# A change to a kernel

A Trainium2 kernel in raw Bass. Each change is traced through the code before it is run; then its result is given, and at the end why.

## The inputs

From the reference program:

~~~python
D_MODEL = 1024
BATCH = 1
SEQ = 128
DEPTH = 2
DEC_BATCH = 1
DEC_SEQ = 512
PAST_LEN = 128
GRID_W = 64
H_A = 4
D_A = 64
H_B = 4
D_B = 128
CONV_K = 5
CHUNK = 64
H_C = 4
D_C = 128
WIN_R = 8
WIN_C = 16
N_EXPERTS = 16
D_EXPERT = 1024
EC_FACTOR = 2
Q_BLOCK = 128
ROPE_BASE = 10000.0
EPS = 1e-6
NEG = -1e30
W_A = H_A * 2 * D_A
W_B = H_B * D_B
W_C = H_C * D_C
SPLIT_SIZES = (W_A, W_A, W_A,
               W_B, W_B, W_B, W_B,
               2 * H_B, 2 * H_B,
               W_C, W_C, W_C,
               D_MODEL, D_MODEL, D_MODEL)
D_IN = 3 * W_A + 4 * W_B + 4 * H_B + 3 * W_C + 3 * D_MODEL
kernel_name = 'hybrid_diffusion_prefix_trunk_step'
_drawn_inputs = setup_inputs
def setup_inputs(seed: int = 0) -> dict:
    key = jax.random.key(seed)
    keys = iter(jax.random.split(key, 40))
    def nrm(shape, scale):
        return jax.random.normal(next(keys), shape, jnp.float32) * scale
    D = D_MODEL
    dt = jnp.exp(jax.random.uniform(next(keys), (DEPTH, 2, H_B), jnp.float32, math.log(1e-3), math.log(1e-1)))
    return {
        'x_prompt': nrm((BATCH, SEQ, D), 1.0),
        'x_sample': nrm((DEC_BATCH, DEC_SEQ, D), 1.0),
        'c': nrm((DEC_BATCH, D), 1.0),
        'cache_diff_k': nrm((DEC_BATCH, DEPTH, PAST_LEN, H_A, 2 * D_A), 1.0),
        'cache_diff_v': nrm((DEC_BATCH, DEPTH, PAST_LEN, H_A, 2 * D_A), 1.0),
        'cache_na_k': nrm((DEC_BATCH, DEPTH, PAST_LEN, H_C, D_C), 1.0),
        'cache_na_v': nrm((DEC_BATCH, DEPTH, PAST_LEN, H_C, D_C), 1.0),
        'state_delta': nrm((DEC_BATCH, DEPTH, 2, H_B, D_B, D_B), 0.1),
        'c_ctx': nrm((D,), 1.0),
        'w_ada': nrm((DEPTH, D, 6 * D), 0.5 * D ** -0.5),
        'b_ada': nrm((DEPTH, 6 * D), 0.02),
        'g_norm1': 1.0 + nrm((DEPTH, D), 0.02),
        'g_norm2': 1.0 + nrm((DEPTH, D), 0.02),
        'w_in': nrm((DEPTH, D, D_IN), D ** -0.5),
        'conv_w': nrm((DEPTH, CONV_K, 3 * W_B), CONV_K ** -0.5),
        'a_log': jnp.log(jax.random.uniform(next(keys), (DEPTH, 2, H_B), jnp.float32, 1.0, 16.0)),
        'dt_bias': jnp.log(jnp.expm1(dt)),
        'g_onorm': 1.0 + nrm((DEPTH, D_B), 0.02),
        'lam_qk': nrm((DEPTH, 4, D_A), 0.1),
        'g_subln': 1.0 + nrm((DEPTH, 2 * D_A), 0.02),
        'rpb': nrm((DEPTH, H_C, 2 * WIN_R - 1, 2 * WIN_C - 1), 0.1),
        'w_br_a': nrm((DEPTH, W_A, D), W_A ** -0.5),
        'w_br_b': nrm((DEPTH, W_B, D), W_B ** -0.5),
        'w_br_c': nrm((DEPTH, W_C, D), W_C ** -0.5),
        'w_out': nrm((DEPTH, D, D), D ** -0.5),
        'w_router': nrm((DEPTH, D, N_EXPERTS), D ** -0.5),
        'w_e_gate': nrm((DEPTH, N_EXPERTS, D, D_EXPERT), D ** -0.5),
        'w_e_up': nrm((DEPTH, N_EXPERTS, D, D_EXPERT), D ** -0.5),
        'w_e_down': nrm((DEPTH, N_EXPERTS, D_EXPERT, D), D_EXPERT ** -0.5),
        'g_final': 1.0 + nrm((D,), 0.02),
    }
def setup_inputs(seed=0):
    import zlib
    import numpy as np
    out = dict(_drawn_inputs(seed))
    spreads = {}
    factors = {'cache_na_k': 3.719,
     'cache_na_v': 3.182,
     'state_delta': 3.342,
     'g_norm2': 6.615,
     'g_onorm': 8.0,
     'g_subln': 8.0,
     'rpb': 64.0,
     'g_final': 8.555}
    for name, (base, spread) in spreads.items():
        noise = np.random.default_rng([zlib.crc32(name.encode()), seed]).standard_normal(out[name].shape)
        drawn = base * np.exp(spread * noise) if base else spread * noise
        out[name] = __import__('jax').numpy.asarray(drawn.astype(out[name].dtype))
    for name, factor in factors.items():
        out[name] = (out[name] * factor).astype(out[name].dtype)
    return out
~~~

## The kernel

This version passes the check below. Parts that the changes do not touch are left out, as marked.

~~~python
import math
from contextlib import ExitStack
import numpy as np
import concourse.bass as bass
from concourse import mybir
F32 = mybir.dt.float32
ALU = mybir.AluOpType
ACT = mybir.ActivationFunctionType
AX = mybir.AxisListType.X
P = 128
D = 1024
KD = D // P
DEPTH = 2
TS, TP = 512, 128
T = TS + TP
NT = T // P
NTS = TS // P
H = 4
BR = H * P
NE, DE = 16, 1024
SLS = 2 * TS // NE
SLP = 2 * TP // NE
SL = SLS + SLP
NPAIR = NE // 2
SLOTP = 32
NPT = NE * SLOTP // P
GRID_W = 64
GROWS = TS // GRID_W
WIN_R, WIN_C = 8, 16
CONV = 5
EPS = 1e-6
NEG = -1e30
RING = 3
PADW = T + 8
SEG = dict(qa=0, ka=512, va=1024, qb=1536, kb=2048, vb=2560, zb=3072, ab=3584,
           qc=3600, kc=4112, vc=4624, ga=5136, gb=6160, gc=7184)
V_BADA, V_G1, V_G2, V_CONV, V_GO, V_GS = 0, 48, 56, 64, 124, 125
V_ROWS = 126
UNITS_OF = dict(ada=1, fm=5, tm=5, br=5)
FILL = []
# ... lines 41 to 47 left out
SPILLED = [_f for _f in FILL if _f[0] not in ("ada", "fold")]
PLAN = [("ada", a) for a in range(4)] + [("qb", 0), ("kb", 0), ("vb", 0), ("zb", 0)]
PLAN += [_f for _f in FILL if _f[0] != "fold"]
PLAN += [("br" + b, i) for b in "abc" for i in (0, 1)] + [("wo", 0), ("wo", 1)]
def kind_of(name):
    return "ada" if name == "ada" else "tm" if name in ("va", "vc") else "br" if name.startswith("br") else "fm"
CHUNK_AT, UNIT_AT = {}, {}
# ... lines 55 to 58 left out
PRE_CHUNKS, PRE_UNITS = len(PLAN), _u
LAYER_UNITS = PRE_UNITS
MOE = []
# ... lines 62 to 68 left out
MOE_AT = {_m: _q for _q, _m in enumerate(MOE)}
NMOE = len(MOE)
LAYER_CHUNKS = PRE_CHUNKS + NMOE
FIRST_UNITS = KD + 2
SIDE_SLOTS = [(_e, _w) for _e in range(NE + 1) for _w in "dmu" if (_e < NE if _w == "u" else _e)]
PASSES = [range(0, 4), range(4, 6), range(6, 8)]
SIDE_WORK = []
# ... lines 76 to 85 left out
SIDE = [_s for _s in SIDE]
SIDE_NO = {_w: _i for _i, (_s, _w) in enumerate(SIDE)}
NGATHER = 3 * KD
XADDS = 10 + len(PASSES) * KD + 2
def side_at(slot):
    return [w for s, w in SIDE if s == slot]
def side_before(e):
    return sum(1 for s, w in SIDE if s != "rest" and s[0] < e)
assert PRE_CHUNKS % RING == 0 and NMOE % RING == 0
def moe_no(l, e, part):
    return l * NMOE + MOE_AT[e, part]
def unit_no(l, name, i=0, j=0):
    return FIRST_UNITS + l * LAYER_UNITS + UNIT_AT[name, i] + j
def chunk_no(l, name, i=0):
    return l * LAYER_CHUNKS + CHUNK_AT[name, i]
def chunk_used(c):
    l, q = c // LAYER_CHUNKS, c % LAYER_CHUNKS
    if q < PRE_CHUNKS:
        name, i = PLAN[q]
        return "unit_computed", unit_no(l, name, i) + UNITS_OF[kind_of(name)]
    return "moe_computed", l * NMOE + q - PRE_CHUNKS + 1
CST = {}
# ... lines 108 to 112 left out
CSTW = _at
def constants():
    c = np.zeros((P, CSTW), np.float32)
    def put(name, a):
        o, w = CST[name]
        c[:, o:o + w] = a.reshape(P, w)
# ... lines 119 to 144 left out
NSTAGE = 9
STAGED = [len(range(_d, 5 * len(SPILLED), NSTAGE)) for _d in range(NSTAGE)]
STEPS = (6, 3, 2, 2, 2, 2, 2, 2, 3, 2, 3, 2, 2, 2, 2, 4)
GAPS = {("l2", _j): 5 for _j in range(8)}
# ... lines 149 to 151 left out
def fill_units():
    units = []
    for name, i in FILL:
        if name == "ada":
            units.append((name, i, 0, 2))
        elif name == "fold":
            units.append((name, i, 0, 1))
        else:
            units += [(name, i, j, 8) for j in range(5)]
    return units
# ... lines 162 to 167 left out
        for _ in range(n):
# ... lines 169 to 177 left out
DRAINS = drains()
def stage_no(name, i, j):
    return 5 * SPILLED.index((name, i)) + j
GROUPS = [(0, 0), (1, 3), (0, 1), (1, 2), (0, 2), (1, 1), (0, 3), (1, 0), (0, 4), (1, 4)]
NG = len(GROUPS)
ADDS = [g in ((0, 2), (1, 1), (0, 3), (1, 0), (1, 4)) for g in GROUPS]
AUNITS = [(-1, NTS)] + [(h, qt) for h in range(H) for qt in range(NTS)]
NA = len(AUNITS)
NPV = 1 + H
class Signals(dict):
    def __init__(self, nc, ctx):
        super().__init__()
        self.nc, self.ctx = nc, ctx
    def __missing__(self, name):
        self[name] = self.ctx.enter_context(self.nc.semaphore(name))
        return self[name]
class Chain:
    def __init__(self, eng, sem):
        self.eng, self.sem, self.n = eng, sem, 0
    def mark(self, ins):
        ins.then_inc(self.sem, 1)
        self.n += 1
    def wait(self):
        self.eng.wait_ge(self.sem, self.n)
    def link(self, ins):
        self.mark(ins)
        self.wait()
def build(nc, A, O):
    with ExitStack() as ctx:
        sig = Signals(nc, ctx)
        def sb(name, words):
            return ctx.enter_context(nc.sbuf_tensor(name, [P, words], F32))
# ... lines 210 to 214 left out
        vcol = sb("vcol", V_ROWS)
        vrow = sb("vrow", P)
# ... lines 217 to 226 left out
        arena = sb("arena", 26880)
        def C(name):
            o, w = CST[name]
            return cst[:, o:o + w]
        ident = C("ident")
        def at(off, shape):
            n = int(np.prod(shape))
            v = arena[:, off:off + n]
            if len(shape) == 2:
                v = v.rearrange("p (a b) -> p a b", a=shape[0])
            if len(shape) == 3:
                v = v.rearrange("p (a b c) -> p a b c", a=shape[0], b=shape[1])
            return v
# ... lines 240 to 246 left out
        NS = 23880
# ... lines 248 to 254 left out
        Q = [at(7680, (H, T)), xflat[:, 0:H * T].rearrange("p (h t) -> p h t", h=H)]
        K = [at(10240, (H, T)), xflat[:, H * T:2 * H * T].rearrange("p (h t) -> p h t", h=H)]
# ... lines 257 to 271 left out
        XES, XEP = at(0, (NE, KD, SLS)), at(8192, (NE, KD, SLOTP))
# ... lines 273 to 282 left out
        YP = [at(13824, (D,))] + [at(8192 + D * g, (D,)) for g in range(NPT - 1)]
        Ysc = [at(14848, (D,))] + [at(D * j, (D,)) for j in range(NPAIR - 1)]
        ST = hT[:, 0:7, :].rearrange("p k t -> p (k t)")[:, 0:NPAIR * TS].rearrange("p (j t) -> p j t", j=NPAIR)
        STP = hT[:, 7, 0:NPT * TP].rearrange("p (j t) -> p j t", j=NPT)
# ... lines 287 to 289 left out
        ps = [ctx.enter_context(nc.psum_tensor(f"unit{i}", [P, 512], F32)) for i in range(2)]
        W = [ctx.enter_context(nc.psum_tensor(f"work{i}", [P, 512], F32)) for i in range(6)]
        scr = nc.dram_tensor("rpb_scratch", [DEPTH, H * (2 * WIN_R - 1), GRID_W * (2 * GRID_W - 1)], F32).ap()
        spill = nc.dram_tensor("spill", [DEPTH, len(SPILLED), P, H * T], F32).ap()
        xspill = nc.dram_tensor("x_spill", [DEPTH, P, KD * T], F32).ap()
        RPW = 2 * GRID_W - 1
        rpt = vrow[0:H * (2 * WIN_R - 1), 0:RPW]
        def h4(ap):
            return ap[:, :].rearrange("p (h c) -> p h c", h=H)
        def tile_t(t):
            return slice(t * P, (t + 1) * P)
        GRP = ((0, slice(0, TS)), (1, slice(TS, T)))
# ... lines 302 to 316 left out
            def slot_free(c):
                if c >= RING:
                    name, value = chunk_used(c - RING)
                    sp.wait_ge(sig[name], value)
            def load(c, src, words=4096, n=512):
                slot_free(c)
                sp.dma_start(ring[:, c % RING, 0:words].rearrange("p (k n) -> p k n", n=n), src)\
                    .then_inc(sig[f"chunk{c % RING}_loaded"], 16)
            for l in range(DEPTH):
                win = A["w_in"][l].rearrange("(k p) n -> p k n", p=P)
                def load_plan(q):
                    name, i = PLAN[q]
                    c = chunk_no(l, name, i)
                    if name == "ada":
                        load(c, A["w_ada"][l].rearrange("(k p) n -> p k n", p=P)[:, :, 512 * i:512 * i + 512])
                    elif name == "wo":
                        load(c, A["w_out"][l].rearrange("(k p) n -> p k n", p=P)[:, :, 512 * i:512 * i + 512])
                    elif name.startswith("br"):
                        load(c, A["w_br_" + name[2]][l].rearrange("(k p) n -> p k n", p=P)[:, :, 512 * i:512 * i + 512],
                             2048)
                    else:
                        load(c, win[:, :, SEG[name] + 512 * i:SEG[name] + 512 * i + 512])
# ... lines 339 to 355 left out
                def spilled(name, i=0):
                    last = stage_no(name, i, 4)
                    for d in range(NSTAGE):
                        n = (last - d + NSTAGE) // NSTAGE
                        sp.wait_ge(sig[f"stage{d}_stored"], 16 * (l * STAGED[d] + n))
                def back(dst, name, i, done):
                    sp.dma_start(dst, spill[l, SPILLED.index((name, i))]).then_inc(sig[done], 16)
                def flat(x):
                    return x.rearrange("p a b -> p (a b)")
# ... lines 365 to 409 left out
        def _(pool):
            pool.dma_start(cst[:, :], A["consts"]).then_inc(sig["consts_loaded"], 16)
            for i, n in enumerate(("c", "c_ctx", "g_final")):
                src = A[n][0] if n == "c" else A[n]
                pool.dma_start(crow[8 * i:8 * i + 8, :], src.rearrange("(k p) -> k p", p=P))\
                    .then_inc(sig["cond_loaded"], 16)
            for l in range(DEPTH):
                if l:
                    pool.wait_ge(sig["x_added"], l * XADDS)
                rows = [(V_BADA, 48, A["b_ada"][l].rearrange("(m p) -> m p", p=P)),
                        (V_G1, 8, A["g_norm1"][l].rearrange("(m p) -> m p", p=P)),
                        (V_G2, 8, A["g_norm2"][l].rearrange("(m p) -> m p", p=P)),
                        (V_GO, 1, A["g_onorm"][l:l + 1, :]), (V_GS, 1, A["g_subln"][l:l + 1, :])]
                for r, n, src in rows:
                    pool.dma_start(vrow[r:r + n, :], src).then_inc(sig["vectors_loaded"], 16)
                for j in range(CONV):
                    pool.dma_start(vrow[V_CONV + 12 * j:V_CONV + 12 * j + 12, :],
                                   A["conv_w"][l, j].rearrange("(c p) -> c p", p=P)).then_inc(sig["vectors_loaded"], 16)
                pool.dma_start(al, A["a_log"][l].rearrange("d h -> (d h)").partition_broadcast(P))\
                    .then_inc(sig["small_loaded"], 16)
                pool.dma_start(dtb, A["dt_bias"][l].rearrange("d h -> (d h)").partition_broadcast(P))\
                    .then_inc(sig["small_loaded"], 16)
                pool.dma_start(lq, A["lam_qk"][l].rearrange("a d -> (a d)").partition_broadcast(P))\
                    .then_inc(sig["small_loaded"], 16)
                pool.dma_start(wab, A["w_in"][l].rearrange("(k p) n -> p k n", p=P)[:, :, SEG["ab"]:SEG["ab"] + 16])\
                    .then_inc(sig["small_loaded"], 16)
                pool.dma_start(wrt, A["w_router"][l].rearrange("(k p) n -> p k n", p=P)).then_inc(sig["small_loaded"], 16)
                for d in range(2):
                    pool.dma_start(state[d], A["state_delta"][0, l, d].rearrange("h k v -> k h v"))\
                        .then_inc(sig["state_loaded"], 16)
                pool.wait_ge(sig["qk_squared"], 2 * H * (l + 1))
                pool.wait_ge(sig["vectors_turned"], l + 1)
                pool.memset(rpt, 0.0).then_inc(sig["rpb_cleared"], 1)
                pool.wait_ge(sig["rpb_cleared"], l + 1)
                pool.dma_start(rpt[:, GRID_W - WIN_C:GRID_W + WIN_C - 1], A["rpb"][l].rearrange("h a b -> (h a) b"))\
                    .then_inc(sig["rpb_loaded"], 16)
                pool.wait_ge(sig["rpb_loaded"], 16 * (l + 1))
                pool.dma_start(scr[l].rearrange("r (c x) -> r c x", c=GRID_W),
                               rpt.unsqueeze(1).to_broadcast([H * (2 * WIN_R - 1), GRID_W, RPW]))\
                    .then_inc(sig["rpb_padded"], 16)
                pool.wait_ge(sig["delta_turned"], H * (l + 1))
                pool.wait_ge(sig["state_stored"], 32 * (l + 1))
                for i, (kk, vv) in enumerate((("cache_diff_k", "cache_diff_v"), ("cache_na_k", "cache_na_v"))):
                    pool.dma_start(ctok[i], A[kk][0, l]).then_inc(sig["cache_loaded"], 16)
                    pool.dma_start(cval[i], A[vv][0, l]).then_inc(sig["cache_loaded"], 16)
                pool.wait_ge(sig["rpb_padded"], 16 * (l + 1))
                for h in range(H):
                    b = bmt[h % 2]
                    if h == 1:
                        pool.wait_ge(sig["pv_computed"], NPV * (2 * l + 1))
                    if h >= 2:
                        pool.wait_ge(sig["bias_used"], NTS * (l * H + h - 1))
                    off = (l * H + h) * (2 * WIN_R - 1) * GRID_W * RPW + GRID_W - 1
                    src = bass.AP(scr.tensor, off, [[RPW - 1, GRID_W], [GRID_W * RPW, 2 * WIN_R - 1], [1, GRID_W]])
                    for rr in range(2):
                        pool.dma_start(b[rr * GRID_W:(rr + 1) * GRID_W, rr:rr + 2 * WIN_R - 1, :], src)\
                            .then_inc(sig[f"bias{h % 2}_loaded"], 16)
                    pool.wait_ge(sig[f"bias{h % 2}_loaded"], 32 * (l * H // 2 + h // 2 + 1))
                    b3 = b[:, 1:2 * WIN_R - 1, :]
                    pool.tensor_tensor(b3, b3, C("negm").unsqueeze(1).to_broadcast([P, 2 * WIN_R - 2, GRID_W]), ALU.add)\
                        .then_inc(sig["bias_ready"], 1)
        @block.tensor
        def _(pe):
# ... lines 473 to 475 left out
            def begin(n):
                if n >= 2:
                    pe.wait_ge(sig["unit_emptied"], n - 1)
                return ps[n % 2]
            def chunk_in(c):
                pe.wait_ge(sig[f"chunk{c % RING}_loaded"], 16 * (c // RING + 1))
                return ring[:, c % RING, :].rearrange("p (k n) -> p k n", n=512)
            def used(ins):
                ins.then_inc(sig["unit_computed"], 1)
            def project(l, name, i, src, kk=KD, wait=None):
# ... lines 486 to 488 left out
                for m in range(4):
                    for k in range(kk):
                        if wait and m == 0:
                            pe.wait_ge(*wait(k))
                        last = mm(bank[:, tile_t(m)], w[:, k, m * P:(m + 1) * P], src[:, k, TS:T],
                                  start=k == 0, stop=k == kk - 1)
                used(last)
                for m in range(4):
# ... lines 497 to 500 left out
                    used(last)
            def ada(l, a):
                w = chunk_in(chunk_no(l, "ada", a))
                big = begin(unit_no(l, "ada", a))
                cond = ccol[:, 0:16].rearrange("p (g k) -> p k g", g=2)
                for r in range(2):
                    for q in range(4):
                        last = mm(big[32 * q:32 * q + 2, :], cond[:, 2 * q + r, :], w[:, 2 * q + r, :],
                                  start=r == 0, stop=r == 1)
                    if r == 1:
                        used(last)
                    yield
            def fold(l, a):
                pe.wait_ge(sig["unit_emptied"], unit_no(l, "ada", a, 1))
                if l or a:
                    pe.wait_ge(sig["mod_ready"], 12 * l + a)
                for m in range(4):
                    last = mm(W[5][:, 2 * m:2 * m + 2], adarow[a >= 4][:, tile_t(m)], C("fold"), start=True, stop=True)
                last.then_inc(sig["ada_folded"], 1)
                yield
            def fill_rows(l, name, i):
                w = chunk_in(chunk_no(l, name, i))
                bank = begin(unit_no(l, name, i))
                for m in range(4):
                    for k in range(KD):
                        last = mm(bank[:, tile_t(m)], w[:, k, m * P:(m + 1) * P], hT[:, k, TS:T],
                                  start=k == 0, stop=k == KD - 1)
                        if m == 3 and k == KD - 1:
                            used(last)
                        if k % 4 == 3:
                            yield
                for m in range(4):
                    bank = begin(unit_no(l, name, i, 1 + m))
                    for k in range(KD):
                        last = mm(bank[:, :], w[:, k, m * P:(m + 1) * P], hT[:, k, 0:TS],
                                  start=k == 0, stop=k == KD - 1)
                        if k == KD - 1:
                            used(last)
                        yield
            def fill_tokens(l, name, i):
                w = chunk_in(chunk_no(l, name, i))
                for t in range(NT):
                    big = begin(unit_no(l, name, i, t))
                    for k in range(KD):
                        last = mm(big[:, :], hT[:, k, tile_t(t)], w[:, k, :], start=k == 0, stop=k == KD - 1)
                        if k == KD - 1:
                            used(last)
                        yield
            def filler(l):
                for name, i in FILL:
                    if name == "ada":
                        yield from ada(l, i)
                    elif name == "fold":
                        yield from fold(l, i)
                    elif kind_of(name) == "tm":
                        yield from fill_tokens(l, name, i)
                    else:
                        yield from fill_rows(l, name, i)
            def norm_sum(n, k):
                pe.wait_ge(sig["squared"], n * KD + k + 1)
                mm(W[0][:, :], ones[:, :], sqb[:, k % 2, 0:TS], start=k == 0, stop=k == KD - 1)
                mm(W[1][:, 0:TP], ones[:, :], sqb[:, k % 2, TS:T], start=k == 0, stop=k == KD - 1)\
                    .then_inc(sig["square_summed"], 1)
            pe.wait_ge(sig["consts_loaded"], 16)
            pe.wait_ge(sig["x_loaded"], 32)
            for k in range(KD):
                big = begin(k)
                for t in range(NTS):
                    last = tr(big[:, tile_t(t)], xtok[:, t, tile_t(k)], ident)
                used(last)
            for half in range(2):
                big = begin(KD + half)
                for k in range(4):
                    last = tr(big[:, tile_t(k)], xtok[:, NTS, tile_t(4 * half + k)], ident)
                used(last)
            pe.wait_ge(sig["cond_silu"], 1)
            pe.wait_ge(sig["cond_loaded"], 48)
            tr(W[0][:, 0:24], crow[0:24, :], ident[0:24, 0:24]).then_inc(sig["cond_turned"], 1)
            pe.wait_ge(sig["cond_ready"], 1)
            for l in range(DEPTH):
                pe.wait_ge(sig["vectors_loaded"], 160 * (l + 1))
                tr(W[2][:, 0:V_ROWS], vrow[0:V_ROWS, :], ident[0:V_ROWS, 0:V_ROWS]).then_inc(sig["vectors_turned"], 1)
                for a in range(4):
                    for _ in ada(l, a):
                        pass
                    if a:
                        for _ in fold(l, a - 1):
                            pass
                for _ in fold(l, 3):
                    pass
                if l == 0:
                    for k in range(KD):
                        norm_sum(0, k)
                for i, s in enumerate(("qb", "kb", "vb", "zb")):
                    project(l, s, 0, hT, wait=(lambda k: (sig["h_ready"], 2 * l * KD + k + 1)) if i == 0 else None)
                fills = filler(l)
                def fill(gap):
                    for _ in range(GAPS[gap]):
                        next(fills, None)
# ... lines 600 to 733 left out
                for h in range(H):
                    if h:
                        pe.wait_ge(sig["delta_turned"], H * l + h)
                    for t in range(NTS):
                        tr(W[0][:, tile_t(t)], otok[:, t, tile_t(h)], ident)
                    tr(W[1][:, 0:TP], otok[:, NTS, tile_t(h)], ident).then_inc(sig["o_turned"], 1)
                    fill(("o", h))
                for _ in fills:
# ... lines 742 to 856 left out
                for k in range(KD):
                    pe.wait_ge(sig["h_ready"], (2 * l + 1) * KD + k + 1)
                    mm(W[2][0:NE, :], wrt[:, k, :], hT[:, k, 0:TS], start=k == 0, stop=k == KD - 1)
                    last = mm(W[3][0:NE, 0:TP], wrt[:, k, :], hT[:, k, TS:T], start=k == 0, stop=k == KD - 1)
                last.then_inc(sig["logits_rowed"], 1)
                pe.wait_ge(sig["logits_copied"], l + 1)
                for t in range(NT):
# ... lines 864 to 866 left out
                for t in range(NTS):
                    tr(W[3][0:NE, tile_t(t)], aff[:, t, :], ident)
                tr(W[4][0:NE, 0:TP], aff[:, NTS, :], ident).then_inc(sig["aff_turned"], 1)
                for t in range(NT):
                    for half in range(2):
# ... lines 872 to 882 left out
                def spread(j):
                    n, e, cols = (SLS, 2 * j, slice(0, TS)) if j < NPAIR else (SLOTP, 4 * (j - NPAIR), slice(TS, T))
                    for bank, src in ((W[0], posm), (W[1], affK)):
                        for c in range(P // n):
                            last = mm(bank[n * c:n * c + n, 0:cols.stop - cols.start],
                                      ident[0:NE, e + c:e + c + 1].to_broadcast([NE, n]), src[0:NE, cols],
                                      start=True, stop=True)
                    last.then_inc(sig["spread_computed"], 1)
# ... lines 891 to 905 left out
                pe.wait_ge(sig["gathered"], NGATHER * l + 2 * KD)
                def scatter(bank, part, k):
                    for j in PASSES[part]:
                        last = mm(bank[:, :], Ysc[j][:, tile_t(k)], ST[:, j, :],
                                  start=j == PASSES[part][0], stop=j == PASSES[part][-1])
                    last.then_inc(sig["scatter_computed"], 1)
# ... lines 912 to 929 left out
                def side_free(n):
                    if n:
                        kind = SIDE[n - 1][1][0]
                        done = sum(1 for s, w in SIDE[:n] if w[0] == kind)
                        if kind == "scatter":
                            pe.wait_ge(sig["x_added"], XADDS * l + 10 + done)
                        elif kind == "spread":
                            pe.wait_ge(sig["spread_ready"], (NPAIR + NPT) * l + done)
                        else:
                            pe.wait_ge(sig["gathered"], NGATHER * l + 2 * KD + done)
# ... lines 940 to 970 left out
                def turn_hidden(e):
                    pe.wait_ge(sig["hid_ready"], l * NE + e + 1)
                    if l * NE + e:
                        pe.wait_ge(sig["hidT_ready"], l * NE + e)
                    side_free(side_before(e + 1))
                    for m in range(4):
                        tr(W[0][:, tile_t(m)], hid[:, tile_t(m)], ident)
                    for m in range(2):
                        last = tr(W[1][:, tile_t(m)], hidp[:, tile_t(m)], ident)
                    last.then_inc(sig["hid_turned"], 1)
                for e in range(NE + 1):
# ... lines 982 to 994 left out
                        side_work((e, "u"))
                        expert_chunk(e, "u1")
                side_work("rest")
                side_free(len(SIDE))
                pe.wait_ge(sig["left_copied"], NE * (l + 1))
                pe.wait_ge(sig["right_copied"], NE * (l + 1))
                for half in range(2):
                    for k in range(4):
                        for g in range(NPT):
                            last = mm(W[3 + half][:, tile_t(k)], YP[g][:, tile_t(4 * half + k)], STP[:, g, :],
                                      start=g == 0, stop=g == NPT - 1)
                    last.then_inc(sig["scatter_computed"], 1)
                for k in range(KD):
                    if k >= 2:
                        pe.wait_ge(sig["x_added"], XADDS * (l + 1) - KD + k - 1)
                    scatter(W[2 + 3 * (k % 2)], 2, k)
                    if k:
                        norm_sum(2 * l + 2, k - 1)
                norm_sum(2 * l + 2, KD - 1)
            pe.wait_ge(sig["h_scaled"], (2 * DEPTH + 1) * KD)
            for t in range(NT):
                for half in range(2):
                    n = 2 * t + half
                    if n >= 2:
                        pe.wait_ge(sig["y_copied"], n - 1)
                    for k in range(4):
                        last = tr(W[2 + half][:, tile_t(k)], hT[:, 4 * half + k, tile_t(t)], ident)
                    last.then_inc(sig["y_turned"], 1)
        @block.scalar
        def _(act):
# ... lines 1025 to 1030 left out
            def unit(n):
                act.wait_ge(sig["unit_computed"], n + 1)
                return ps[n % 2]
            def emptied(ins):
                ins.then_inc(sig["unit_emptied"], 1)
            def copy_context(n, dst, f=ACT.Copy):
                emptied(a_(dst, h4(unit(n)), f))
            def copy_unit(n, dst, f=ACT.Copy):
                emptied(a_(dst, unit(n)[:, :], f))
            def ada(l, a):
                n = unit_no(l, "ada", a)
                big = unit(n)
                emptied(a_(adarow[a >= 4], big[:, :], ACT.Copy))
            def fold(l, a):
                act.wait_ge(sig["ada_folded"], 12 * l + a + 1)
                a_(mod[:, 4 * a:4 * a + 4, :], W[5][:, 0:8].rearrange("p (m g) -> p m g", g=2), ACT.Copy)\
                    .then_inc(sig["mod_ready"], 1)
            def square(n, k):
                if k >= 2:
                    act.wait_ge(sig["square_summed"], n * KD + k - 1)
                a_(sqb[:, k % 2, :], xT[:, k, :], ACT.Square).then_inc(sig["squared"], 1)
            def root(n):
                act.wait_ge(sig["square_summed"], (n + 1) * KD)
                act.wait_ge(sig["consts_loaded"], 16)
                a_(rt[:, 0, 0:TS], W[0][:, :], ACT.Sqrt, bias=eps, scale=1.0 / D)
                a_(rt[:, 0, TS:T], W[1][:, 0:TP], ACT.Sqrt, bias=eps, scale=1.0 / D).then_inc(sig["rooted"], 1)
            def norm(l):
                for k in range(KD):
                    if l:
                        act.wait_ge(sig["x_added"], XADDS * l - KD + k + 1)
                    elif k == 0:
                        act.wait_ge(sig["unit_emptied"], FIRST_UNITS)
                    square(2 * l, k)
                root(2 * l)
            def shift(n, base):
                for k in range(KD):
                    act.wait_ge(sig["h_scaled"], n * KD + k + 1)
                    for g, cols in GRP:
                        last = a_(hT[:, k, cols], hT[:, k, cols], ACT.Identity, bias=mod[:, base + k, g:g + 1])
                    last.then_inc(sig["h_ready"], 1)
            act.wait_ge(sig["cond_loaded"], 48)
            a_(crow[0:16, :], crow[0:16, :], ACT.Silu).then_inc(sig["cond_silu"], 1)
            for k in range(KD):
                copy_unit(k, xT[:, k, 0:TS])
            for half in range(2):
                copy_context(KD + half, xT[:, 4 * half:4 * half + 4, TS:T])
            for l in range(DEPTH):
                for a in range(4):
                    ada(l, a)
                    fold(l, a)
                if l == 0:
                    norm(0)
                shift(2 * l, 0)
                def drain(gap):
                    for name, i, j in DRAINS[gap]:
                        if name == "fold":
                            fold(l, i)
                            continue
                        if name == "ada":
                            act.wait_ge(sig["x_moved"], 16 * (2 * l + 1))
                            ada(l, i)
                            continue
                        n = stage_no(name, i, j)
                        if n < NSTAGE:
                            act.wait_ge(sig["x_moved"], 16 * (2 * l + 1))
                        else:
                            act.wait_ge(sig[f"stage{n % NSTAGE}_stored"], 16 * (l * STAGED[n % NSTAGE] + n // NSTAGE))
                        copy_unit(unit_no(l, name, i, j), stage[n % NSTAGE])
                def conv_silu(m):
                    act.wait_ge(sig["conv_done"], 12 * l + m + 1)
                    i, h = m // H, m % H
                    a_(cT[i][:, h, 0:TS], cvt[:, m % 2, 0:TS], ACT.Silu)
                    a_(cT[i][:, h, TS:T], cvt[:, m % 2, TS + 4:T + 4], ACT.Silu).then_inc(sig["conv_silu"], 1)
# ... lines 1104 to 1234 left out
                    def copy_probs(i):
                        h, qt = AUNITS[i]
                        act.wait_ge(sig["probs_turned"], NA * nb + i + 1)
                        if h < 0:
                            a_(aT[:, NTS, :], ps[0][:, :], ACT.Copy).then_inc(sig["probs_copied"], 1)
                            return
                        if qt == 0:
                            act.wait_ge(sig["pv_computed"], NPV * nb + 1 + h)
                        a_(aT[:, 0:NTS, tile_t(qt)], h4(ps[0]), ACT.Copy).then_inc(sig["probs_copied"], 1)
                        if qt == NTS - 1:
                            act.wait_ge(sig["ctx_turned"], H * nb + h + 1)
                            a_(aT[:, NTS, :], ps[1][:, :], ACT.Copy).then_inc(sig["ctx_copied"], 1)
                    def copy_out(h):
                        act.wait_ge(sig["pv_computed"], NPV * nb + h + 2)
                        out = oaT if br == 0 else ocT
                        if h < 0:
                            a_(out[:, :, TS:T], h4(ps[1]), ACT.Copy).then_inc(sig["attn_out"], 1)
                        else:
                            a_(out[:, h, 0:TS], ps[1][:, :], ACT.Copy).then_inc(sig["attn_out"], 1)
# ... lines 1254 to 1293 left out
                def gate_units(name, i, j, half, v, gbase):
                    n = unit_no(l, name, i, j)
                    if half:
                        act.wait_ge(sig["x_added"], v)
                    bank = unit(n)
                    for k in range(4):
# ... lines 1300 to 1302 left out
                    for k in range(4):
                        emptied(a_(xtmp[:, k % 2, :], unit(n + 1 + k)[:, :], ACT.Copy,
                                   scale=mod[:, gbase + 4 * half + k, 0:1]))
                        act.wait_ge(sig["x_added"], v + 2 + k)
                        square(2 * l + 1, 4 * half + k)
                for half in range(2):
# ... lines 1309 to 1311 left out
                a_(stat[:, 95:96], eps, ACT.Exp)
                act.wait_ge(sig["logits_rowed"], l + 1)
                a_(affT[0:NE, 0:TS], W[2][0:NE, :], ACT.Copy)
                a_(affT[0:NE, TS:T], W[3][0:NE, 0:TP], ACT.Copy).then_inc(sig["logits_copied"], 1)
# ... lines 1316 to 1322 left out
                def keep_sample(n, bank, part, k):
                    act.wait_ge(sig["gather_computed"], n + 1)
                    a_(XES[:, 8 * part:8 * part + 8, k, :], bank[:, :].rearrange("p (e s) -> p e s", e=8), ACT.Copy)\
                        .then_inc(sig["gathered"], 1)
# ... lines 1327 to 1334 left out
                def side_copy(slot):
                    for name, part, k in side_at(slot):
                        if name == "gather":
                            keep_sample(NGATHER * l + 2 * KD + k, W[1], 1, k)
                        if name == "spread":
                            act.wait_ge(sig["spread_computed"], (NPAIR + NPT) * l + k + 1)
                            dst, w = (ST[:, k, :], TS) if k < NPAIR else (STP[:, k - NPAIR, :], TP)
                            a_(dst, W[1][:, 0:w], ACT.Copy).then_inc(sig["spread_copied"], 1)
                def gate_hidden(e):
                    act.wait_ge(sig["moe_computed"], moe_no(l, e, "g1") + 1)
                    if l * NE + e:
                        act.wait_ge(sig["hid_turned"], l * NE + e)
                    a_(hid, ps[0][:, :], ACT.Silu)
                    a_(hidp, W[3][:, 0:256], ACT.Silu).then_inc(sig["hid_gated"], 1)
                def copy_turned(e):
                    act.wait_ge(sig["hid_turned"], l * NE + e + 1)
                    a_(hidT, W[0][:, :].rearrange("p (m h s) -> p m h s", m=4, h=2), ACT.Copy)
                    a_(hidTp, W[1][:, 0:256].rearrange("p (m q s) -> p m q s", m=2, q=4), ACT.Copy)\
                        .then_inc(sig["hidT_ready"], 1)
                def copy_left(e):
                    act.wait_ge(sig["moe_computed"], moe_no(l, e, "d1") + 1)
                    r, rp = SLS * (e % 2), SLOTP * (e % 4)
                    a_(Ysc[e // 2][r:r + SLS, 0:512], W[2][0:SLS, :], ACT.Copy)
                    for c in range(2):
                        last = a_(YP[e // 4][rp:rp + SLOTP, 256 * c:256 * c + 256],
                                  W[5][SLOTP * c:SLOTP * c + SLOTP, 0:256], ACT.Copy)
                    last.then_inc(sig["left_copied"], 1)
# ... lines 1362 to 1384 left out
            act.wait_ge(sig["y1_stored"], 16 * (NT // 2))
            act.wait_ge(sig["new_k_stored"], 32 * DEPTH)
            act.wait_ge(sig["new_v_stored"], 32 * DEPTH)
            act.wait_ge(sig["state_stored"], 32 * DEPTH)
            act.wait_ge(sig["rpb_padded"], 16 * DEPTH)
        @block.vector
        def _(dve):
            v_ = nc.vector
            ch = Chain(dve, sig["vec_chain"])
            TT, TSC, STT = v_.tensor_tensor, v_.tensor_scalar, v_.scalar_tensor_tensor
            def cols4(x, w=P):
                return x.unsqueeze(2).to_broadcast([P, H, w])
            def heads(m):
                return m.unsqueeze(1).to_broadcast([P, H, P])
            def norm_scale(n, col):
                dve.wait_ge(sig["rooted"], n + 1)
                ch.link(v_.reciprocal(rt[:, 0, :], rt[:, 0, :]))
                for k in range(KD):
                    for g, cols in GRP:
                        last = STT(hT[:, k, cols], xT[:, k, cols], col(k, g), rt[:, 0, cols], ALU.mult, ALU.mult)
                    last.then_inc(sig["h_scaled"], 1)
            v_.memset(ones[:, :], 1.0)
            dve.wait_ge(sig["cond_turned"], 1)
            v_.tensor_copy(ccol[:, :], W[0][:, 0:24]).then_inc(sig["cond_ready"], 1)
            dve.wait_ge(sig["consts_loaded"], 16)
            for l in range(DEPTH):
                lam0 = 0.8 - 0.6 * math.exp(-0.3 * l)
                dve.wait_ge(sig["vectors_turned"], l + 1)
                ch.link(v_.tensor_copy(vcol[:, :], W[2][:, 0:V_ROWS]))
                dve.wait_ge(sig["mod_ready"], 12 * l + 4)
                ch.link(TT(mod[:, 0:16, :], mod[:, 0:16, :],
                           vcol[:, 0:16].unsqueeze(2).to_broadcast([P, 16, 2]), ALU.add))
                ch.link(STT(amod[:, 0], mod[:, 8:16, :], 1.0, vcol[:, V_G1:V_G1 + 8].unsqueeze(2).to_broadcast([P, KD, 2]),
                            ALU.add, ALU.mult))
                norm_scale(2 * l, lambda k, g: amod[:, 0, k, g:g + 1])
# ... lines 1420 to 1426 left out
                for i, s in enumerate(("qb", "kb", "vb")):
                    for h in range(H):
# ... lines 1429 to 1432 left out
                        src, dst = pre[:, (i % 2) * H + h, :], cvt[:, m % 2, :]
                        taps = [vcol[:, V_CONV + 12 * j + m:V_CONV + 12 * j + m + 1] for j in range(CONV)]
                        ch.link(TSC(dst, src[:, 0:T + 4], taps[0], None, ALU.mult))
                        for j in range(1, CONV):
# ... lines 1437 to 1464 left out
                for i, (d, t) in enumerate(GROUPS):
# ... lines 1466 to 1510 left out
                    dve.wait_ge(sig["s0_ready"], n + 1)
                    v_.tensor_copy(mx[0][:, 0:1], ident[:, 0:1]).then_inc(sig["s_ready"], 1)
                    for s in range(3):
                        dve.wait_ge(sig["tct_computed"], 3 * n + s + 1)
# ... lines 1515 to 1667 left out
                        def merge(dst, gate, prod):
                            if b == 0:
                                TT(dst, gate, prod, ALU.mult).then_inc(sig["merged_ready"], 1)
                            else:
                                ch.link(TT(prod, gate, prod, ALU.mult))
                                TT(dst, dst, prod, ALU.add).then_inc(sig["merged_ready"], 1)
# ... lines 1674 to 1680 left out
                def add_x(n, half):
                    dve.wait_ge(sig["unit_emptied"], n + 1)
                    x = xT[:, 4 * half:4 * half + 4, :]
                    TT(x[:, :, TS:T], x[:, :, TS:T], xtmpp, ALU.add).then_inc(sig["x_added"], 1)
                    for k in range(4):
                        dve.wait_ge(sig["unit_emptied"], n + 2 + k)
                        TT(x[:, k, 0:TS], x[:, k, 0:TS], xtmp[:, k % 2, :], ALU.add).then_inc(sig["x_added"], 1)
                dve.wait_ge(sig["x_moved"], 16 * (2 * l + 2))
                for half in range(2):
                    add_x(unit_no(l, "wo", half), half)
                dve.wait_ge(sig["mod2_ready"], l + 1)
                dve.wait_ge(sig["x_added"], XADDS * l + 10)
                norm_scale(2 * l + 1, lambda k, g: amod[:, 1, k, g:g + 1])
                ch.mark(v_.memset(onesr[0:NE, :], 1.0))
# ... lines 1695 to 1717 left out
                def one_hot(dst, t, e0, n, w):
                    return TT(dst.rearrange("p (e s) -> p e s", e=n), C("iota")[:, 0:w].unsqueeze(1).to_broadcast([P, n, w]),
                              post[:, t, e0:e0 + n].unsqueeze(2).to_broadcast([P, n, w]), ALU.is_equal)
# ... lines 1721 to 1726 left out
                def gate_up(e):
                    dve.wait_ge(sig["moe_computed"], moe_no(l, e, "u1") + 1)
                    dve.wait_ge(sig["hid_gated"], l * NE + e + 1)
                    TT(hid, ps[1][:, :], hid, ALU.mult)
                    TT(hidp, W[4][:, 0:256], hidp, ALU.mult).then_inc(sig["hid_ready"], 1)
                def copy_right(e):
                    dve.wait_ge(sig["moe_computed"], moe_no(l, e, "d1") + 1)
                    r, rp = SLS * (e % 2), SLOTP * (e % 4)
                    v_.tensor_copy(Ysc[e // 2][r:r + SLS, 512:1024], W[2][SLS:2 * SLS, :])
                    for c in range(2, 4):
                        last = v_.tensor_copy(YP[e // 4][rp:rp + SLOTP, 256 * c:256 * c + 256],
                                              W[5][SLOTP * c:SLOTP * c + SLOTP, 0:256])
                    last.then_inc(sig["right_copied"], 1)
                def add_scattered(n, bank, k):
                    dve.wait_ge(sig["scatter_computed"], (XADDS - 10) * l + n + 1)
                    if n >= KD:
                        dve.wait_ge(sig["x_added"], XADDS * l + 10 + (n - KD if n < 2 * KD else KD + k) + 1)
                    x = xT[:, k, 0:TS]
                    STT(x, bank[:, :], mod[:, 40 + k, 0:1], x, ALU.mult, ALU.add).then_inc(sig["x_added"], 1)
                def side_add(slot):
                    for name, part, k in side_at(slot):
                        if name == "scatter":
                            add_scattered(KD * part + k, W[1], k)
                        if name == "spread":
                            dve.wait_ge(sig["spread_copied"], (NPAIR + NPT) * l + k + 1)
                            if k < NPAIR:
                                last = STT(ST[:, k, :], W[0][:, :], C("pm64"), ST[:, k, :], ALU.is_equal, ALU.mult)
                            else:
                                last = STT(STP[:, k - NPAIR, :], W[0][:, 0:TP], C("pm32"), STP[:, k - NPAIR, :],
                                           ALU.is_equal, ALU.mult)
                            last.then_inc(sig["spread_ready"], 1)
# ... lines 1758 to 1760 left out
                        copy_right(e - 1)
                        side_add((e, "m"))
                    if e < NE:
                        side_add((e, "u"))
                        gate_up(e)
                side_add("rest")
                for half in range(2):
                    dve.wait_ge(sig["scatter_computed"], (XADDS - 10) * l + 2 * KD + half + 1)
                    for k in range(4):
                        x = xT[:, 4 * half + k, TS:T]
                        last = STT(x, W[3 + half][:, tile_t(k)], mod[:, 40 + 4 * half + k, 1:2], x, ALU.mult, ALU.add)
                    last.then_inc(sig["x_added"], 1)
                for k in range(KD):
                    add_scattered(2 * KD + 2 + k, W[2 + 3 * (k % 2)], k)
                dve.wait_ge(sig["x_added"], XADDS * (l + 1))
            norm_scale(2 * DEPTH, lambda k, g: ccol[:, 16 + k:17 + k])
_OUTS = [("y_prompt", (1, TP, D)), ("y_sample", (1, TS, D)), ("new_diff_k", (1, DEPTH, TP, H, P)),
         ("new_diff_v", (1, DEPTH, TP, H, P)), ("new_na_k", (1, DEPTH, TP, H, P)),
         ("new_na_v", (1, DEPTH, TP, H, P)), ("new_state_delta", (1, DEPTH, 2, H, P, P))]
def kernel(**inputs):
    import concourse.bacc as bacc
# ... lines 1782 to 1784 left out
    for name, a in list(inputs.items()) + [("consts", constants())]:
        a = np.ascontiguousarray(a)
        arrays[f"in_{name}"] = a
        A[name] = nc.dram_tensor(f"in_{name}", a.shape, F32, kind="ExternalInput").ap()
    for name, shape in _OUTS:
        O[name] = nc.dram_tensor(f"out_{name}", shape, F32, kind="ExternalOutput").ap()
# ... lines 1791 to 1794 left out
~~~

## The check

Each version is built for the chip and then run in the instruction-level simulator with its race detector on. The run must end, and the outputs must be finite and agree with the reference within bounds. A version can fail by a data race, a semaphore race, a deadlock, NaN or inf, wrong values, a read of memory that it has not written, or a refusal by the build. The simulator fills memory that was never written with NaN and refuses most reads of bytes that still belong to an earlier tile. The race detector takes semaphore waits and drains, with what follows from them, as order. Queue order serves between TensorE's matmuls and transposes, except in the row-tile case below; on another engine it does not order a compute instruction's write after an earlier compute instruction's read, whatever the distance. It also counts as data races, when nothing orders them, two engines on one PSUM bank and 32-partition quadrant, reads included; two matmuls from different row tiles of one tiling mode into one bank and quadrant; and two Pool instructions in which different Q7 cores both read or both write the same 16 partitions, the cores being counted from each operand's start partition. A wait on an engine's compute instruction covers its earlier compute instructions. Most reads of SBUF or PSUM bytes last written under another tensor's name are refused, padding included.

## Change 1, to the kernel above

~~~diff
--- before.py
+++ after.py
@@ -415,7 +415,7 @@
                     .then_inc(sig["cond_loaded"], 16)
             for l in range(DEPTH):
                 if l:
-                    pool.wait_ge(sig["x_added"], l * XADDS)
+                    pool.wait_ge(sig["logits_rowed"], l)
                 rows = [(V_BADA, 48, A["b_ada"][l].rearrange("(m p) -> m p", p=P)),
                         (V_G1, 8, A["g_norm1"][l].rearrange("(m p) -> m p", p=P)),
                         (V_G2, 8, A["g_norm2"][l].rearrange("(m p) -> m p", p=P)),
@@ -434,6 +434,8 @@
                 pool.dma_start(wab, A["w_in"][l].rearrange("(k p) n -> p k n", p=P)[:, :, SEG["ab"]:SEG["ab"] + 16])\
                     .then_inc(sig["small_loaded"], 16)
                 pool.dma_start(wrt, A["w_router"][l].rearrange("(k p) n -> p k n", p=P)).then_inc(sig["small_loaded"], 16)
+                if l:
+                    pool.wait_ge(sig["x_added"], l * XADDS)
                 for d in range(2):
                     pool.dma_start(state[d], A["state_delta"][0, l, d].rearrange("h k v -> k h v"))\
                         .then_inc(sig["state_loaded"], 16)
@@ -518,6 +520,15 @@
                     last = mm(W[5][:, 2 * m:2 * m + 2], adarow[a >= 4][:, tile_t(m)], C("fold"), start=True, stop=True)
                 last.then_inc(sig["ada_folded"], 1)
                 yield
+            def turn_vectors(l):
+                pe.wait_ge(sig["vectors_loaded"], 160 * (l + 1))
+                tr(W[0][:, 0:V_ROWS], vrow[0:V_ROWS, :], ident[0:V_ROWS, 0:V_ROWS]).then_inc(sig["vectors_turned"], 1)
+            def modulate(l, a):
+                for _ in ada(l, a):
+                    pass
+                if a:
+                    for _ in fold(l, a - 1):
+                        pass
             def fill_rows(l, name, i):
                 w = chunk_in(chunk_no(l, name, i))
                 bank = begin(unit_no(l, name, i))
@@ -578,17 +589,12 @@
             tr(W[0][:, 0:24], crow[0:24, :], ident[0:24, 0:24]).then_inc(sig["cond_turned"], 1)
             pe.wait_ge(sig["cond_ready"], 1)
             for l in range(DEPTH):
-                pe.wait_ge(sig["vectors_loaded"], 160 * (l + 1))
-                tr(W[2][:, 0:V_ROWS], vrow[0:V_ROWS, :], ident[0:V_ROWS, 0:V_ROWS]).then_inc(sig["vectors_turned"], 1)
-                for a in range(4):
-                    for _ in ada(l, a):
+                if l == 0:
+                    turn_vectors(0)
+                    for a in range(4):
+                        modulate(0, a)
+                    for _ in fold(0, 3):
                         pass
-                    if a:
-                        for _ in fold(l, a - 1):
-                            pass
-                for _ in fold(l, 3):
-                    pass
-                if l == 0:
                     for k in range(KD):
                         norm_sum(0, k)
                 for i, s in enumerate(("qb", "kb", "vb", "zb")):
@@ -998,6 +1004,8 @@
                 side_free(len(SIDE))
                 pe.wait_ge(sig["left_copied"], NE * (l + 1))
                 pe.wait_ge(sig["right_copied"], NE * (l + 1))
+                if l + 1 < DEPTH:
+                    turn_vectors(l + 1)
                 for half in range(2):
                     for k in range(4):
                         for g in range(NPT):
@@ -1005,12 +1013,17 @@
                                       start=g == 0, stop=g == NPT - 1)
                     last.then_inc(sig["scatter_computed"], 1)
                 for k in range(KD):
-                    if k >= 2:
+                    if k >= 1:
                         pe.wait_ge(sig["x_added"], XADDS * (l + 1) - KD + k - 1)
-                    scatter(W[2 + 3 * (k % 2)], 2, k)
+                    scatter(W[2 + 2 * (k % 2)], 2, k)
                     if k:
                         norm_sum(2 * l + 2, k - 1)
+                    if k % 2 and l + 1 < DEPTH:
+                        modulate(l + 1, k // 2)
                 norm_sum(2 * l + 2, KD - 1)
+                if l + 1 < DEPTH:
+                    for _ in fold(l + 1, 3):
+                        pass
             pe.wait_ge(sig["h_scaled"], (2 * DEPTH + 1) * KD)
             for t in range(NT):
                 for half in range(2):
@@ -1061,7 +1074,15 @@
                     elif k == 0:
                         act.wait_ge(sig["unit_emptied"], FIRST_UNITS)
                     square(2 * l, k)
+                    if l and k % 2 and l < DEPTH:
+                        modulate(l, k // 2)
+                if l and l < DEPTH:
+                    fold(l, 3)
                 root(2 * l)
+            def modulate(l, a):
+                ada(l, a)
+                if a:
+                    fold(l, a - 1)
             def shift(n, base):
                 for k in range(KD):
                     act.wait_ge(sig["h_scaled"], n * KD + k + 1)
@@ -1075,10 +1096,10 @@
             for half in range(2):
                 copy_context(KD + half, xT[:, 4 * half:4 * half + 4, TS:T])
             for l in range(DEPTH):
-                for a in range(4):
-                    ada(l, a)
-                    fold(l, a)
                 if l == 0:
+                    for a in range(4):
+                        modulate(0, a)
+                    fold(0, 3)
                     norm(0)
                 shift(2 * l, 0)
                 def drain(gap):
@@ -1403,14 +1424,17 @@
                     for g, cols in GRP:
                         last = STT(hT[:, k, cols], xT[:, k, cols], col(k, g), rt[:, 0, cols], ALU.mult, ALU.mult)
                     last.then_inc(sig["h_scaled"], 1)
+            def keep_vectors(l):
+                dve.wait_ge(sig["vectors_turned"], l + 1)
+                ch.link(v_.tensor_copy(vcol[:, :], W[0][:, 0:V_ROWS]))
             v_.memset(ones[:, :], 1.0)
             dve.wait_ge(sig["cond_turned"], 1)
             v_.tensor_copy(ccol[:, :], W[0][:, 0:24]).then_inc(sig["cond_ready"], 1)
             dve.wait_ge(sig["consts_loaded"], 16)
             for l in range(DEPTH):
                 lam0 = 0.8 - 0.6 * math.exp(-0.3 * l)
-                dve.wait_ge(sig["vectors_turned"], l + 1)
-                ch.link(v_.tensor_copy(vcol[:, :], W[2][:, 0:V_ROWS]))
+                if l == 0:
+                    keep_vectors(0)
                 dve.wait_ge(sig["mod_ready"], 12 * l + 4)
                 ch.link(TT(mod[:, 0:16, :], mod[:, 0:16, :],
                            vcol[:, 0:16].unsqueeze(2).to_broadcast([P, 16, 2]), ALU.add))
@@ -1764,6 +1788,8 @@
                         side_add((e, "u"))
                         gate_up(e)
                 side_add("rest")
+                if l + 1 < DEPTH:
+                    keep_vectors(l + 1)
                 for half in range(2):
                     dve.wait_ge(sig["scatter_computed"], (XADDS - 10) * l + 2 * KD + half + 1)
                     for k in range(4):
@@ -1771,7 +1797,7 @@
                         last = STT(x, W[3 + half][:, tile_t(k)], mod[:, 40 + 4 * half + k, 1:2], x, ALU.mult, ALU.add)
                     last.then_inc(sig["x_added"], 1)
                 for k in range(KD):
-                    add_scattered(2 * KD + 2 + k, W[2 + 3 * (k % 2)], k)
+                    add_scattered(2 * KD + 2 + k, W[2 + 2 * (k % 2)], k)
                 dve.wait_ge(sig["x_added"], XADDS * (l + 1))
             norm_scale(2 * DEPTH, lambda k, g: ccol[:, 16 + k:17 + k])
 _OUTS = [("y_prompt", (1, TP, D)), ("y_sample", (1, TS, D)), ("new_diff_k", (1, DEPTH, TP, H, P)),
~~~

### Trace

1. The hunks, in order.
- Pool, layer top: the wait `x_added >= l * XADDS` becomes `logits_rowed >= l`. It precedes the DMAs into `vrow`, `al`, `dtb`, `lq`, `wab` and `wrt`.
- Pool: the `x_added` wait moves to just before the `state` loads.
- PE: new `turn_vectors` (bank `W[0]`, was `W[2]`) and `modulate` (`ada(a)`, then `fold(a - 1)`).
- PE, layer top: vectors, ada and fold run there only for l == 0.
- PE, MoE tail: `turn_vectors(l + 1)` comes before the prompt scatter.
- PE, last loop: the wait starts at k = 1, scatter banks become `W[2]`/`W[4]`, `modulate(l + 1, k // 2)` follows odd k, and `fold(l + 1, 3)` ends it.
- ACT: `norm` gains `modulate` after odd k and `fold(l, 3)` before `root`. New ACT `modulate` is `ada(a)`, then `fold(a - 1)`.
- ACT, layer top: the `ada`/`fold` pairs become `modulate(0, a)` and `fold(0, 3)`, for l == 0.
- DVE: `keep_vectors` reads `W[0]` and writes `vcol`. It runs at the top for l == 0 and after `side_add("rest")` for l + 1.
- DVE: the final `add_scattered` banks become `W[2 + 2 * (k % 2)]`.

2. Pool waits at l = 1. `logits_rowed >= 1` is raised by the last router matmul of layer 0, so `wrt` has been read by then. Layer 0's `vrow` was transposed (`vectors_turned`), then served as `rpt`. Pool itself waited for `rpb_padded >= 16`, so the DMA reading `rpt` has landed. `state` keeps the full wait of 36. The placement of `wab`, `al`, `dtb` and `lq` is in omitted lines, so their overlap with MoE buffers stays open.

3. Scatter banks. `XADDS = 10 + 3*8 + 2 = 36`. At l = 0 the two prompt adds bring the count to 28. At k = 1 PE waits for `36 - 8 + 0 = 28` before writing `W[4]`, which held prompt half 1. At k = 2 it waits for 29, the add of k = 0 out of `W[2]`; at k = 7 for 34, the add of k = 5 out of `W[4]`. At k = 0 `W[2]` is released by `left_copied` and `right_copied`. DVE names the same banks. This rotation is sound.

4. Does `W[5]` clash with the new fold? Its last MoE readers are `copy_left` and `copy_right`, both awaited by PE at 16 per layer. The scatter has left `W[5]`. ACT's copy to `mod` raises `mod_ready`, and PE waits for `mod_ready >= 12 * l + a` before each rewrite. The bank is ordered.

5. Can the layer-1 interleave deadlock? PE at k = 1 runs scatter(1), norm_sum(0), ada(1,0). ACT performs square(0), square(1), then waits for ada(1,0). At k = 3 PE runs scatter(3), norm_sum(2), ada(1,1), fold(1,0). ACT's square(3) needs `square_summed >= 16 + 2`, met by norm_sum(0) and (1), and x_added 32, met after scatter(3). ACT then takes ada(1,1) and fold(1,0) in PE's order. At k = 7 the pattern is the same with ada(1,3) and fold(1,2), followed by norm_sum(7) and fold(1,3). No cycle shows. SP's full load order is partly left out.

6. Are `ps[0]` and `ps[1]` free for ada(1,0)? PE waited for `hid_ready` of expert 15, which follows `gate_up`'s read of `ps[1]` and, through `hid_gated`, ACT's read of `ps[0]`. They are free.

7. Who guards the SBUF buffer `adarow`? ACT `ada` writes `adarow[a >= 4]`, so every a of 0..3 writes `adarow[0]`. PE `fold` reads `adarow[a >= 4][:, tile_t(m)]`, the same buffer.
The old ACT order was ada(0), fold(0), ada(1). Its fold(0) waited for `ada_folded >= 1`, so PE had read the buffer before ada(1) overwrote it.
The new ACT order is ada(0), ada(1), fold(0). Before the ada(1) copy stands only `unit_computed >= unit_no(0,"ada",1) + 1`.

8. Hand run at layer 0. `FIRST_UNITS = 10`; PLAN begins with the four ada entries at one unit each, so their units are 10 to 13 if the omitted numbering is sequential.
- PE: ada(0,0) computes unit 10; ada(0,1) computes unit 11 and raises `unit_computed` to 12. It then enters fold(0,0), which waits for `unit_emptied >= 11` and issues four matmuls reading `adarow[0]`.
- ACT: it copies unit 10 to `adarow[0]`, giving `unit_emptied` 11. At `unit_computed >= 12` it copies unit 11 to `adarow[0]`. Only then does it wait for `ada_folded >= 1`.
The increment releasing ACT's copy belongs to the matmul before the fold's reads, so it does not cover them. The fold's wait of 11 is met by unit 10's copy and says nothing of unit 11's. The read and the second write are thus unordered. The next guard, `ada_folded`, stands after the write. The old data can also be lost, making `mod[:, 0:4]` hold the second block's modulation.
The same gap recurs for a = 2 and 3 (ACT writes a = 2 before waiting for fold 1), and in layer 1 inside `norm`.

9. Could an omitted ACT helper contain a wait? `a_` at lines 1025 to 1030 is unseen. A helper waiting for fold(0) is implausible, because the printed protocol puts that wait in `fold`.

10. `W[0]` at layer 0. `turn_vectors(0)` writes `W[0]`, and DVE reads it in `keep_vectors(0)`. PE's next writer is norm_sum(0,0), guarded by `squared >= 1`. ACT reaches that square through `unit_emptied`, `unit_computed` and `ada_folded`, none raised by DVE. `vec_chain` is awaited by DVE alone in the printed lines. The DVE read and the PE write of `W[0]` therefore have no printed order either. Formerly the vectors were in `W[2]`, out of norm_sum's way. The Trainium skill's page "PSUM — Partial Sum Buffer" asks for semaphore guarding by bank and quadrant.

11. `W[0]` at layer 1. DVE's `keep_vectors(1)` precedes its prompt adds and is linked. PE norm_sum(2,0) comes after the k = 1 wait for 28, so that instance is ordered. `vcol` and `mod[:, 0:16]` are no longer needed by the printed tail, which reads `mod[:, 40 + k]`.

12. Weighing. Two unordered pairs appear at layer 0: `adarow[0]` (ACT write against PE fold read), met first, and `W[0]` (DVE read against PE write). Neither depends on data or on omitted MoE lines. Wrong modulation values could follow from the first, but the detector should report the missing order before any output is compared. The forecast is a data race on `adarow`.

Verdict before the run: it fails with a data race (chance of passing: 4 in 100).

### Result

The version failed with a data race.

~~~text
RaceCondition: Single-core race (core 0)
WRITE(arena) without proper synchronization with prior op READ(arena) which is PE instruction #59, but this WRITE is only synchronized with PE instructions through #58.
Prior Instruction I-1100 :  PE Matmult wait:S[unit_emptied]>=11 out=[dt.float32@work5_set:[[512, 128], [1, 2]]] in=[dt.float32@cst_set+2307:[[2309, 128], [1, 2]], dt.float32@arena_set+7680:[[26880, 128], [1, 128]]] start_tensor_calc=True stop_tensor_calc=True tile_size=(128, 128) tile_position=(0, 0) 
Current Instruction I-14599 : ACT Activation wait:S[unit_computed]>=12 out=[dt.float32@arena_set+7680:[[26880, 128], [1, 512]]] in=[dt.float32@unit1_set:[[512, 128], [1, 512]], 0, 1, 0] func=ActivationFunctionType.Copy  update:S[unit_emptied]++1
~~~

## Trying a fix

Steps 7 and 8 found it: PE #59 is fold(0,0) reading arena+7680, I-14599 the ada(0,1) copy released by `unit_computed` 12, whose PE increment covers only #58. ACT must fold first. Step 10's `W[0]` overlap needs `W[2]` at layer 0.

~~~diff
--- before.py
+++ after.py
@@ -523,5 +523,6 @@
             def turn_vectors(l):
                 pe.wait_ge(sig["vectors_loaded"], 160 * (l + 1))
-                tr(W[0][:, 0:V_ROWS], vrow[0:V_ROWS, :], ident[0:V_ROWS, 0:V_ROWS]).then_inc(sig["vectors_turned"], 1)
+                tr(W[0 if l else 2][:, 0:V_ROWS], vrow[0:V_ROWS, :], ident[0:V_ROWS, 0:V_ROWS])\
+                    .then_inc(sig["vectors_turned"], 1)
             def modulate(l, a):
                 for _ in ada(l, a):
@@ -1081,7 +1082,7 @@
                 root(2 * l)
             def modulate(l, a):
-                ada(l, a)
                 if a:
                     fold(l, a - 1)
+                ada(l, a)
             def shift(n, base):
                 for k in range(KD):
@@ -1427,5 +1428,5 @@
             def keep_vectors(l):
                 dve.wait_ge(sig["vectors_turned"], l + 1)
-                ch.link(v_.tensor_copy(vcol[:, :], W[0][:, 0:V_ROWS]))
+                ch.link(v_.tensor_copy(vcol[:, :], W[0 if l else 2][:, 0:V_ROWS]))
             v_.memset(ones[:, :], 1.0)
             dve.wait_ge(sig["cond_turned"], 1)
~~~

ACT now waits for `ada_folded` before each later ada copy. PE still computes ada(a) before fold(a - 1), which needs only the previous unit emptied, so no cycle arises. `W[2]` restores layer 0's passing bank; at layer 1 `W[0]` is ordered by `x_added` 28. The remaining risk is the left-out placement of the early Pool loads and SP's load order, which may hide another race or deadlock. A pass is somewhat more likely than not. Chance of passing: 66 in 100.

The patched version passed the check.

The pass confirms both edits together: the fault is cured and the change's early loads and layer-1 interleave stay. It was not run on a chip. Given up are ACT copying ada(a) before fold(a - 1) and the use of `W[0]` for layer 0's vectors. The `W[2]` hunks were not tested alone; a PE wait for the `vcol` copy could replace them. The forecast's "needs only the previous unit emptied" is false: `fold` also has `pe.wait_ge(sig["mod_ready"], 12 * l + a)`, which ACT's earlier fold meets.

## Why change 1 failed

The deciding rule is the check's: a wait on an engine's compute instruction covers that engine's compute instructions only up to that one. Before change 1, ACT's fold(a) came before ada(a + 1), so its `ada_folded` wait stood between PE's read of `adarow[0]` and the overwrite.

For `W[0]` the rule is that two engines on one PSUM bank and quadrant need an order, reads included. The vectors in `W[2]` kept DVE's read away from norm_sum.

The Trainium skill's overview says that the engines run in parallel and synchronize only through semaphores, so a chip is exposed too: the fold could read block 1's rows as block 0's modulation. Chip result: not run.

The trace in hindsight. The forecast was right, and steps 7 and 8 decided it.

The unit numbering, assumed sequential in step 8, is confirmed for units 10 and 11 by the two wait values. Step 9 guessed about the left-out `a_`; the printed instruction carries only the `unit_computed` wait. Step 2 left buffer overlaps open and step 5 left SP's load order open; the patched version's pass settles both for the checker only.

Step 10's second fault, DVE's read of `W[0]` against norm_sum(0,0), holds in the printed lines, though the failing run stopped on `adarow` first. No run showed it by itself: the patched version uses `W[2]` again at layer 0 in `turn_vectors` and `keep_vectors`.

To carry over. When a produce/consume pair is software-pipelined across two engines through one single buffer, check that the wait for the previous consumer still stands before the next overwrite, and that the semaphore awaited is raised by that consumer's last read, or by something ordered after it, and not by an instruction before it.
